# A change to a kernel

A Trainium2 kernel in raw Bass. Each change is traced through the code before it is run; then its result is given, and at the end why.

## The inputs

From the reference program:

~~~python
D_MODEL = 1024
BATCH = 1
SEQ = 256
DEPTH = 2
DEC_BATCH = 8
DEC_SEQ = 1
PAST_LEN = 2048
PAGE_SIZE = 128
PLE_DIM = 256
EPS = 1e-6
ROPE_BASE = 10000.0
CONV_DIM = 512
CONV_WIDTH = 31
CONV_STATE = CONV_WIDTH - 1
RET_HEADS = 4
RET_DK = 128
RET_DV = 256
RET_CHUNK = 128
MLA_HEADS = 8
MLA_Q_LORA = 384
MLA_KV_LORA = 256
MLA_NOPE = 64
MLA_ROPE = 32
MLA_V = 64
MLA_QK = MLA_NOPE + MLA_ROPE
MLA_QBLOCK = 128
D_FF = -(-8 * D_MODEL // (3 * 256)) * 256
IN_SIZES = (2 * CONV_DIM, RET_HEADS * RET_DK, RET_HEADS * RET_DK, RET_HEADS * RET_DV, RET_HEADS * RET_DV,
            MLA_Q_LORA, MLA_KV_LORA, MLA_ROPE, 3 * D_MODEL)
IN_DIM = sum(IN_SIZES)
kernel_name = 'hybrid_conv_retention_mla_decoder_step'
~~~

The reference program's inputs, by name, type and shape:

~~~text
x_prompt: float32 [1, 256, 1024]
x_sample: float32 [8, 1, 1024]
p_prompt: float32 [2, 1, 256, 256]
p_sample: float32 [2, 8, 1, 256]
cache_ckv: float32 [2, 160, 128, 256]
cache_kpe: float32 [2, 160, 128, 32]
state_ret: float32 [2, 8, 4, 128, 256]
state_conv: float32 [2, 8, 30, 512]
page_table: int32 [8, 16]
g_mix: float32 [2, 1024]
w_in: float32 [2, 1024, 7840]
w_dw: float32 [2, 31, 512]
b_dw: float32 [2, 512]
g_cln: float32 [2, 512]
b_cln: float32 [2, 512]
w_conv_out: float32 [2, 512, 1024]
g_rgn: float32 [2, 1024]
w_ret_out: float32 [2, 1024, 1024]
g_qa: float32 [2, 384]
w_uq: float32 [2, 384, 768]
g_qn: float32 [2, 96]
g_kva: float32 [2, 256]
w_uk: float32 [2, 256, 512]
w_uv: float32 [2, 256, 512]
g_kn: float32 [2, 96]
w_mla_out: float32 [2, 512, 1024]
w_out: float32 [2, 1024, 1024]
g_ffn: float32 [2, 1024]
w_gate: float32 [2, 1024, 2816]
w_up: float32 [2, 1024, 2816]
w_down: float32 [2, 2816, 1024]
g_ple: float32 [2, 1024]
w_ple_gate: float32 [2, 1024, 1024]
w_ple_proj: float32 [2, 256, 1024]
~~~

## The kernel

This version passes the check below. Parts that the changes do not touch are left out, as marked.

~~~python
from contextlib import ExitStack
import numpy as np
import concourse.bass as bass
from concourse import mybir
F32 = mybir.dt.float32
F32R = mybir.dt.float32r
I32 = mybir.dt.int32
ALU = mybir.AluOpType
ACT = mybir.ActivationFunctionType
AX = mybir.AxisListType
ds = bass.ds
P = 128
DEPTH, D, TP, NB = 2, 1024, 256, 8
T = TP + NB
KT = D // P
# ... lines 16 to 19 left out
HM, NOPE, ROPE, VD = 8, 64, 32, 64
QK = NOPE + ROPE
QL, KVL = 384, 256
PAST, PAGE = 2048, 128
NT = PAST // PAGE
FF = 2816
FT = FF // P
# ... lines 27 to 31 left out
B0, C0 = {}, {}
NBLK = NCHUNK = 0
for _name, _b, _c in STAGES:
    B0[_name], C0[_name] = NBLK, NCHUNK
    NBLK += _b
    NCHUNK += _c
RING = 4
# ... lines 39 to 48 left out
for _name, _w in (("g_mix", KT), ("g_ffn", KT), ("g_ple", KT), ("w_dw", CT * 32), ("b_dw", CT), ("g_cln", CT),
                  ("b_cln", CT), ("g_rgn", KT), ("g_qa", 3), ("g_kva", 2), ("g_qn", 1), ("g_kn", 1)):
    VEC[_name] = _n
# ... lines 52 to 58 stand in the diff
        base = -(-nc.sbuf_base // 32) * 32
        top = [0]
        names = {}
        def at_offset(name, cols, offset, dt=F32, shape=None):
            names[name] = (offset, cols * 4)
            return nc.alloc_sbuf_tensor_at(name, [P] + (shape or [cols]), dt, offset=base + offset)
        def place(name, shape, dt=F32):
            cols = int(np.prod(shape))
            off = top[0]
            top[0] += -(-cols * 4 // 32) * 32
            return at_offset(name, cols, off, dt, list(shape))
        xT = place("xT", [KT, T])
        h_hi = place("h_hi", [KT, T], F32R)
        h_lo = place("h_lo", [KT, T], F32R)
        w_raw = [place(f"w_raw{r}", [8 * P]) for r in range(RING)]
        w_hi = [place(f"w_hi{r}", [8 * P], F32R) for r in range(RING)]
# ... lines 75 to 78 left out
        pages = place("pages", [NB * NT], I32)
# ... lines 80 to 84 left out
        off_ukt = top[0]
        uk_t = place("uk_t", [HM, 256])
        zt = place("zt", [4, T])
# ... lines 88 to 94 stand in the diff
        qt_hi = place("qt_hi", [NB, 2, HM], F32R)
        qt_lo = place("qt_lo", [NB, 2, HM], F32R)
# ... lines 97 to 105 stand in the diff
        gate = place("gate", [KT, T])
        off_s = top[0]
        s_hi = place("s_hi", [KT, T], F32R)
        s_lo = place("s_lo", [KT, T], F32R)
# ... lines 110 to 115 stand in the diff
        o = off_u
# ... lines 117 to 120 left out
        qk = at_offset("qk", KT * T, o, F32, [KT, T]); o += KT * T * 4
# ... lines 122 to 130 left out
        state = [at_offset(f"state{i}", 1024, off_ukt + 4096 * i, F32, [HR, DV]) for i in range(2)]
# ... lines 132 to 143 stand in the diff
        qa_lo = at_offset("qa_lo", 3 * T, off_s + 3 * T * 4, F32R, [3, T])
        ckvT = at_offset("ckvT", 2 * T, off_s + 6 * T * 4, F32, [2, T])
        km = at_offset("km", HM * T, off_s + 8 * T * 4, F32, [HM, T])
# ... lines 147 to 161 stand in the diff
        assert base + total <= nc.sbuf_usable_end, (base, total, end1, end2, a_end, nc.sbuf_usable_end)
        ctx.enter_context(nc.sbuf_tensor("arena", [P, (base + total - nc.sbuf_base) // 4 + 1], F32))
        bank = [ctx.enter_context(nc.psum_tensor(f"bank{i}", [P, 512], F32)) for i in range(8)]
        DMA = 16
        class Sem:
            def __init__(self, name, per=1, credit=0):
                self.s = ctx.enter_context(nc.semaphore(name))
                self.per, self.credit = per, credit
            def at(self, l, n):
                return l * self.per + (n + self.credit)
        settled = {e: Sem(f"settled_{i}") for i, e in enumerate((nc.sync.engine, nc.gpsimd.engine, nc.tensor.engine, nc.vector.engine))}
        def settle(eng):
            eng.sem_inc(settled[eng.engine].s, 1)
# ... lines 175 to 177 left out
            def one(self):
                self.n += 1
                return 1
# ... lines 181 to 184 left out
        ident = tb("ident", P)
        ones = tb("ones", P)
        tables_loaded = Sem("tables_loaded")
        w_loaded = [Sem(f"w_loaded{r}", 16 * ((NBLK - r + RING - 1) // RING)) for r in range(RING)]
        w_split = Sem("w_split", NBLK, 1)
        w_high = Sem("w_high", NBLK)
        w_begun = Sem("w_begun", NBLK)
        chunk_ready = Sem("chunk_ready", NCHUNK)
        chunk_free = Sem("chunk_free", NCHUNK, 4)
        h_high = Sem("h_high", 3 * KT)
        h_low = Sem("h_low", 3 * KT)
        x_sq = Sem("x_sq", 3 * KT)
        x_sum = Sem("x_sum", 3 * KT)
        x_root = Sem("x_root", 3)
        rstd_ready = Sem("rstd_ready", 3)
        NEXP = 4 + 8 + 24 + FT + 8
        exp_ready = Sem("exp_ready", NEXP)
# ... lines 202 to 242 left out
        gn_root = Sem("gn_root", HR)
# ... lines 244 to 250 stand in the diff
        kvq_sum = Sem("kvq_sum", 2)
# ... lines 252 to 256 left out
        own_stored = Sem("own_stored", 32)
# ... lines 258 to 280 left out
        at_o = Sem("at_o", HM)
# ... lines 282 to 288 stand in the diff
        c_kss = Sem("c_kss", NB)
# ... lines 290 to 308 left out
        t_lat = Sem("t_lat", NB)
        t_fin = Sem("t_fin", NB)
        uvs_ready = Sem("uvs_ready")
        uvs_copied = Sem("uvs_copied")
        mla_high = Sem("mla_high")
        mla_split = Sem("mla_split")
        mix_done = Sem("mix_done", KT)
# ... lines 316 to 321 left out
        p_low = Sem("p_low")
# ... lines 323 to 331 stand in the diff
            sp.dma_start(xT[:, :, :], x_in).then_inc(tables_loaded.s, DMA)
            sp.dma_start(vecs[:, :, :], vec_in).then_inc(tables_loaded.s, DMA)
            sp.dma_start(pages[0:1, :], pages_in).then_inc(tables_loaded.s, DMA)
            sp.wait_ge(tables_loaded.s, 4 * DMA)
            with sp.Fori(0, DEPTH) as l:
# ... lines 337 to 340 left out
                def load_blocks(a, b):
                    whole = (b - a) // RING
                    if whole > 0:
                        with sp.Fori(0, whole) as j:
                            for r in range(RING):
                                load_block(j * RING + (a + r), r, j * RING + (a + r - RING + 1))
                    for n in range(a + whole * RING, b):
                        load_block(n, n % RING, n - RING + 1)
                sp.wait_ge(w_split.s, w_split.at(l, 0))
                sp.dma_start(conv_stage[:, :, :, :], conv_in[ds(l, 1)].rearrange("o p c b w -> (o p) c b w"))\
                    .then_inc(conv_state_loaded.s, DMA)
                for r in range(RING):
                    load_block(r, r, 0)
# ... lines 354 to 360 stand in the diff
                def store_state(b, i):
                    sp.wait_ge(st_new.s, st_new.at(l, b + 1))
                    sp.dma_start(ret_sample_out[ds(l * NB + b, 1)].rearrange("o h d e -> d (o h) e"), state[i][:, :, :])\
                        .then_inc(st_stored[i].s, DMA)
# ... lines 365 to 376 left out
                    sp.wait_ge(st_stored[i].s, st_stored[i].at(l, 64))
# ... lines 378 to 402 stand in the diff
            for i in range(2):
                sp.wait_ge(st_stored[i].s, DEPTH * 64)
            sp.wait_ge(x_final.s, 1)
            sp.dma_start(y_out, xT[:, :, :]).then_inc(y_stored.s, DMA)
            sp.wait_ge(y_stored.s, DMA)
        @block.gpsimd
# ... lines 409 to 432 stand in the diff
            pe.wait_ge(tables_loaded.s, 4 * DMA)
# ... lines 434 to 438 left out
            with pe.Fori(0, DEPTH) as l:
# ... lines 440 to 457 left out
                def stream_chunk(stage, m, kt, rhs, wait_k=None):
                    t0 = m * kt
                    chunk(C0[stage] + m, C0[stage] + m,
                          [(B0[stage] + (t0 + k) // 8, B0[stage] + (t0 + k) // 8, (t0 + k) % 8 * P) for k in range(kt)],
                          rhs, wait_k=wait_k)
                h = (h_hi, h_lo)
                s_ = (s_hi, s_lo)
# ... lines 465 to 471 stand in the diff
                token_sums(0)
# ... lines 473 to 593 left out
                for step in range(HM + 3):
# ... lines 595 to 599 left out
                    if 0 <= hd < HM:
# ... lines 601 to 603 left out
                        mm(bank[4 + hd % 2][0:QK, 0:T], rot, qm[0:QK, hd, :], start=True, stop=True).then_inc(uq_rot.s, 1)
# ... lines 605 to 611 stand in the diff
                    if step < HM:
# ... lines 613 to 648 left out
                for hd in range(HM):
# ... lines 650 to 658 left out
                    if hd:
                        pe.wait_ge(at_oc.s, at_oc.at(l, hd))
                    r = slice(hd % 2 * VD, hd % 2 * VD + VD)
# ... lines 662 to 675 stand in the diff
                            pe.wait_ge(c_ktc.s, c_ktc.at(l, b + 1))
                        elif tp >= 2:
                            pe.wait_ge(c_lo.s, c_lo.at(l, b * 8 + (tp - 1)))
# ... lines 679 to 685 stand in the diff
                    for tp in range(NT // 2):
                        if tp + 1 < NT // 2:
                            turn_pair(tp + 1)
                        pe.wait_ge(c_lo.s, c_lo.at(l, b * 8 + (tp + 1)))
                        if tp == 0:
# ... lines 691 to 697 stand in the diff
                            ins = mm(o, kpeT[:, t // 4, :], q_pe[i][:, t % 4, :], start=False, stop=True)
                            if t == NT - 1:
# ... lines 700 to 709 left out
                def tail_step(tail, step):
# ... lines 711 to 717 left out
                    else:
                        pe.wait_ge(t_p.s, t_p.at(l, b + 1))
                        pe.wait_ge(t_l.s, t_l.at(l, b + 1))
# ... lines 721 to 738 stand in the diff
                for hd in range(HM):
# ... lines 740 to 744 left out
                with pe.Fori(0, 2) as i:
# ... lines 746 to 752 stand in the diff
                with pe.Fori(0, 2 * FT // 4) as i:
                    group("ffn_in", i, h, h_there(1))
# ... lines 755 to 763 left out
        def _(act):
            A = act.activation
            def copy(out, in_, **kw):
                return A(out, in_, ACT.Copy, **kw)
            act.sem_inc(v_copied.s, 1)
# ... lines 769 to 807 stand in the diff
                    copy(v_smp[0:NB, ds(i * 512, 512)], bank[6][0:NB, :]).then_inc(v_copied.s, 1)
# ... lines 809 to 821 left out
                for hd in range(HR):
                    act.wait_ge(ret_o.s, ret_o.at(l, hd + 1))
                    copy(oT[:, 2 * hd:2 * hd + 2, 0:TP], bank[6][:, :].rearrange("p (e t) -> p e t", e=2)).then_inc(ret_oc.s, 1)
                    act.wait_ge(ret_st.s, ret_st.at(l, hd + 1))
# ... lines 826 to 831 stand in the diff
                        act.wait_ge(gn_var.s, gn_var.at(l, hd - 1))
                    e = 2 * (hd % 2)
                    A(et[:, e:e + 2, :], oT[:, 2 * hd:2 * hd + 2, :], ACT.Square).then_inc(gn_sq.s, 1)
# ... lines 835 to 853 left out
# ... lines 854 to 866 stand in the diff
                def head_square(k, buf):
                    if k >= 4:
                        act.wait_ge(hn_done.s, hn_done.at(l, k - 3))
                    A(et[0:QK, k % 4, :], buf, ACT.Square).then_inc(hn_sq.s, 1)
                def head_root(k):
# ... lines 872 to 877 stand in the diff
# ... lines 878 to 909 left out
                for hd in range(HM):
# ... lines 911 to 913 left out
                    copy(ap_t[hd % 2][:, :], bank[6][:, 0:3 * P]).then_inc(at_tc.s, 1)
                    act.wait_ge(at_o.s, at_o.at(l, hd + 1))
                    r = slice(hd % 2 * VD, hd % 2 * VD + VD)
# ... lines 917 to 934 stand in the diff
                        act.wait_ge(c_tr.s, c_tr.at(l, b * 8 + (tp + 1)))
                        copy(ct_hi[tp % 2][:, :, :], bank[4 + tp % 2][:, :].rearrange("p (q k) -> p q k", q=4)).then_inc(c_hi.s, 1)
                    high(0)
                    for tp in range(NT // 2):
                        if tp + 1 < NT // 2:
                            high(tp + 1)
                        for u in range(2):
                            t = 2 * tp + u
                            act.wait_ge(c_kn.s, c_kn.at(l, b * NT + (t + 1)))
                            if t == 0:
                                act.wait_ge(c_kss.s, c_kss.at(l, b + 1))
# ... lines 946 to 951 stand in the diff
                            tail_exp(tail)
                def tail_root(b):
                    act.wait_ge(t_tot.s, t_tot.at(l, b + 1))
                    A(kn_r[:, :, :], kn_r[:, :, :], ACT.Sqrt, scale=1.0 / QK, bias=EPS).then_inc(t_root.s, 1)
                def tail_exp(b):
                    act.wait_ge(t_shift.s, t_shift.at(l, b + 1))
# ... lines 958 to 992 stand in the diff
# ... lines 993 to 997 left out
            tt, stt = v.tensor_tensor, v.scalar_tensor_tensor
            def flat(ap):
# ... lines 1000 to 1006 stand in the diff
                def split_x(w, gain):
                    for k in range(KT):
                        v.wait_ge(h_high.s, h_high.at(l, w * KT + k + 1))
                        stt(h_lo[:, k, :], xT[:, k, :], col(gain, k), h_hi[:, k, :].bitcast(F32), ALU.mult, ALU.subtract)\
                            .then_inc(h_low.s, 1)
                    v.wait_ge(x_root.s, x_root.at(l, w + 1))
                    v.reciprocal(rstd[:, :], rstd[:, :]).then_inc(rstd_ready.s, 1)
                    v.wait_ge(rstd_ready.s, rstd_ready.at(l, w + 1))
# ... lines 1015 to 1162 left out
                        v.tensor_scalar(k_mask[i][0:NB, :], k_smp[0:NB, :], tab[0:NB, ds(b + TAB["ident"], 1)], None, ALU.mult)\
# ... lines 1164 to 1285 left out
                def front(b, i, tail):
                    v.wait_ge(c_ksq.s, c_ksq.at(l, b + 1))
                    v.tensor_reduce(sspe[i][:, :], sq[0][:, :, :].rearrange("p h (a r) -> p (h a) r", r=ROPE), AX.X, ALU.add).then_inc(c_kss.s, 1)
                    def low(tp):
                        v.wait_ge(c_hi.s, c_hi.at(l, b * 8 + (tp + 1)))
                        tt(ct_lo[tp % 2][:, :, :], bank[4 + tp % 2][:, :].rearrange("p (q k) -> p q k", q=4),
                           ct_hi[tp % 2][:, :, :].bitcast(F32), ALU.subtract).then_inc(c_lo.s, 1)
                    low(0)
                    for tp in range(NT // 2):
                        if tp + 1 < NT // 2:
                            low(tp + 1)
                        for u in range(2):
                            t = 2 * tp + u
                            v.wait_ge(c_sq.s, c_sq.at(l, b * NT + (t + 1)))
                            v.tensor_reduce(ssq[i][:, t, :], sq[u][:, :, :], AX.X, ALU.add).then_inc(c_ss.s, 1)
                        if tail is not None and tp in (0, 1, 3, 5, 6, 7):
                            tail_step(tail, (0, 1, 3, 5, 6, 7).index(tp))
                def tail_step(tail, step):
# ... lines 1304 to 1309 left out
                    elif step == 1:
                        v.wait_ge(t_root.s, t_root.at(l, b + 1))
# ... lines 1312 to 1318 stand in the diff
                        v.wait_ge(t_mt.s, t_mt.at(l, b + 1))
                        v.tensor_reduce(small[0:HM, 8:9], bank[2][0:HM, 0:P], AX.X, ALU.max).then_inc(dve_step.s, steps.one())
# ... lines 1321 to 1333 left out
                    else:
                        v.wait_ge(t_lat.s, t_lat.at(l, b + 1))
                        tt(small[:, 56:64], bank[2][:, P + 8:P + 16], small[:, 40:48], ALU.add).then_inc(dve_step.s, steps.one())
                        v.wait_ge(dve_step.s, steps.n)
# ... lines 1338 to 1344 stand in the diff
                            ins = tt(lat[:, c, :, ds(b, 1)].rearrange("p h o -> p (h o)"), small[:, 64 + 8 * c:72 + 8 * c], small[:, 56:64], ALU.mult)
                        ins.then_inc(t_fin.s, 1)
# ... lines 1347 to 1361 stand in the diff
                gates("gate_c")
# ... lines 1363 to 1439 left out
def kernel(x_prompt, x_sample, p_prompt, p_sample, cache_ckv, cache_kpe, state_ret, state_conv, page_table,
# ... lines 1441 to 1444 left out
    A = np.asarray
# ... lines 1446 to 1454 left out
    def layer_stream(l):
# ... lines 1456 to 1460 left out
        uq = A(w_uq[l]).reshape(3, P, HM, QK).transpose(1, 2, 0, 3).reshape(P, HM, 3 * QK)
# ... lines 1462 to 1489 left out
    n_phys = cache_ckv.shape[1]
    arrays = {
# ... lines 1492 to 1495 left out
        "uv": np.stack([A(w_uv[l]).reshape(2, P, 512).transpose(1, 0, 2) for l in L]),
# ... lines 1497 to 1504 stand in the diff
    }
# ... lines 1506 to 1522 left out
~~~

## The check

Each version is built for the chip and then run in the instruction-level simulator with its race detector on. The run must end, and the outputs must be finite and agree with the reference within bounds. A version can fail by a data race, a semaphore race, a deadlock, NaN or inf, wrong values, a read of memory that it has not written, or a refusal by the build. The simulator fills memory that was never written with NaN and refuses most reads of bytes that still belong to an earlier tile. The race detector takes semaphore waits and drains, with what follows from them, as order. Queue order serves between TensorE's matmuls and transposes, except in the row-tile case below; on another engine it does not order a compute instruction's write after an earlier compute instruction's read, whatever the distance. It also counts as data races, when nothing orders them, two engines on one PSUM bank and 32-partition quadrant, reads included; two matmuls from different row tiles of one tiling mode into one bank and quadrant; and two Pool instructions in which different Q7 cores both read or both write the same 16 partitions, the cores being counted from each operand's start partition. A wait on an engine's compute instruction covers its earlier compute instructions. Most reads of SBUF or PSUM bytes last written under another tensor's name are refused, padding included.

## Change 1, to the kernel above

~~~diff
--- before.py
+++ after.py
@@ -52,7 +52,7 @@
     _n += _w
 NVEC = _n
 GAMMA = [1.0 - 2.0 ** (-5.0 - h) for h in range(HR)]
-def build(nc, x_in, p_in, stream, uk_in, uv_in, ukt_in, vec_in, tab_in, ckv_in, kpe_in, pages_in, state_in, conv_in,
+def build(nc, x_in, p_in, stream, uk_in, uv_in, ukt_in, vec_in, tab_in, cache_in, pages_in, state_in, conv_in,
           y_out, ckv_out, kpe_out, ret_prompt_out, ret_sample_out, conv_prompt_out, conv_sample_out):
     ctx = ExitStack()
     with ctx:
@@ -88,7 +88,6 @@
         et = place("et", [4, T])
         rstd = place("rstd", [T])
         rsb = place("rsb", [2, T])
-        p_raw = place("p_raw", [2, T])
         kpe_own = place("kpe_own", [T])
         ckv_own = place("ckv_own", [2, NB])
         own = place("own", [HM, NB])
@@ -97,9 +96,9 @@
         qpe4 = place("qpe4", [NB, HM])
         lat = place("lat", [2, HM, NB])
         small = place("small", [96])
-        q_hi = [place(f"q_hi{i}", [2, HM], F32R) for i in range(2)]
-        q_lo = [place(f"q_lo{i}", [2, HM], F32R) for i in range(2)]
-        q_pe = [place(f"q_pe{i}", [4, HM]) for i in range(2)]
+        q_hi = [place(f"q_hi{i}", [2, HM], F32R) for i in range(3)]
+        q_lo = [place(f"q_lo{i}", [2, HM], F32R) for i in range(3)]
+        q_pe = [place(f"q_pe{i}", [4, HM]) for i in range(3)]
         off_mix = top[0]
         mix = place("mix", [KT, T])
         off_g = top[0]
@@ -110,6 +109,7 @@
         off_u = top[0]
         a_hi = at_offset("a_hi", FT * T, off_g, F32R, [FT, T])
         a_lo = at_offset("a_lo", FT * T, off_g + FT * T * 4, F32R, [FT, T])
+        p_raw = at_offset("p_raw", 2 * T, -(-(off_g + 2 * FT * T * 4) // 32) * 32, F32, [2, T])
         p_hi = at_offset("p_hi", 2 * T, off_s, F32R, [2, T])
         p_lo = at_offset("p_lo", 2 * T, off_s + 2 * T * 4, F32R, [2, T])
         yconv = at_offset("yconv", CT * T, off_mix, F32, [CT, T])
@@ -132,12 +132,20 @@
         sT = [at_offset(f"sT{i}", 384, off_ukh + 1536 * i, F32, [384]) for i in range(2)]
         k_mask = [at_offset(f"k_mask{i}", 512, off_ukh + 3072 + 2048 * i, F32, [512]) for i in range(2)]
         ret_stage = at_offset("ret_stage", 1024, names["zt"][0], F32, [HR, DV])
-        ckv = [at_offset(f"ckv{i}", NT * KVL, off_u + 16384 * i, F32, [NT, KVL]) for i in range(2)]
-        kpe = [at_offset(f"kpe{i}", NT * ROPE, off_u + 32768 + 2048 * i, F32, [NT, ROPE]) for i in range(2)]
-        o = off_u + 36864
+        KV = KVL + ROPE
+        cache = [at_offset(f"cache{i}", NT * KV, (off_u, off_u + NT * KV * 4, off_g)[i], F32, [NT, KV]) for i in range(3)]
+        o = off_u + 2 * NT * KV * 4
         vm = at_offset("vm", 2 * 512, o, F32, [2, 512])
-        sq = [at_offset(f"sq{i}", 512, o + 2048 * i, F32, [HM, 64]) for i in range(2)]
-        end2 = o + 4096
+        sq = [at_offset(f"sq{i}", 512, names["et"][0] + 2048 * i, F32, [HM, 64]) for i in range(2)]
+        o += 4096
+        ssq = [at_offset(f"ssq{i}", NT * HM, o + 512 * i, F32, [NT, HM]) for i in range(3)]
+        sspe = [at_offset(f"sspe{i}", NT, o + 1536 + 64 * i, F32, [NT]) for i in range(3)]
+        kn_r = at_offset("kn_r", NT * HM, o + 1728, F32, [NT, HM])
+        sc = at_offset("sc", NT * HM, o + 2240, F32, [NT, HM])
+        pr = at_offset("pr", NT * HM, o + 2752, F32, [NT, HM])
+        kpeT = at_offset("kpeT", 512, o - 4096, F32, [4, P])
+        kpe_n = at_offset("kpe_n", 512, o - 2048, F32, [NT, ROPE])
+        end2 = o + 3264
         qm = at_offset("qm", HM * T, off_g, F32, [HM, T])
         sqg = at_offset("sqg", 5 * T, off_g, F32, [5, T])
         qa_hi = at_offset("qa_hi", 3 * T, off_s, F32R, [3, T])
@@ -147,15 +155,8 @@
         ap_s = [at_offset(f"ap_s{i}", 384, off_ukh + 1536 * i, F32, [384]) for i in range(2)]
         ap_t = [at_offset(f"ap_t{i}", 384, off_ukh + 3072 + 1536 * i, F32, [384]) for i in range(2)]
         oM = at_offset("oM", 4 * T, names["zt"][0], F32, [4, T])
-        ct_hi = [at_offset(f"ct_hi{i}", 512, off_s + 4096 * i, F32R, [4, P]) for i in range(2)]
-        ct_lo = [at_offset(f"ct_lo{i}", 512, off_s + 4096 * i + 2048, F32R, [4, P]) for i in range(2)]
-        kpeT = at_offset("kpeT", 512, off_s + 8192, F32, [4, P])
-        o = off_g
-        ssq = [at_offset(f"ssq{i}", NT * HM, o + 512 * i, F32, [NT, HM]) for i in range(2)]
-        sspe = [at_offset(f"sspe{i}", NT, o + 1024 + 64 * i, F32, [NT]) for i in range(2)]
-        kn_r = at_offset("kn_r", NT * HM, o + 1152, F32, [NT, HM])
-        sc = at_offset("sc", NT * HM, o + 1664, F32, [NT, HM])
-        pr = at_offset("pr", NT * HM, o + 2176, F32, [NT, HM])
+        ct_hi = [at_offset(f"ct_hi{i}", 512, off_ukt + 4096 * i, F32R, [4, P]) for i in range(2)]
+        ct_lo = [at_offset(f"ct_lo{i}", 512, off_ukt + 4096 * i + 2048, F32R, [4, P]) for i in range(2)]
         cv_hi, cv_lo = s_hi, s_lo
         a_end = off_g + 2 * FT * T * 4
         total = max(end1, end2, a_end)
@@ -244,7 +245,8 @@
         gn_y = Sem("gn_y", HR)
         gn_high = Sem("gn_high", HR)
         gn_low = Sem("gn_low", HR)
-        mla_w_loaded = Sem("mla_w_loaded", 48)
+        mla_w_loaded = Sem("mla_w_loaded", 32)
+        p_loaded = Sem("p_loaded", 16)
         ukt_loaded = Sem("ukt_loaded", 16)
         kvq_act = Sem("kvq_act", 5)
         qa_low = Sem("qa_low")
@@ -282,7 +284,8 @@
         at_oc = Sem("at_oc", HM)
         uk_high = Sem("uk_high")
         uk_low = Sem("uk_low")
-        ck_loaded = [Sem(f"ck_loaded{i}", 4 * 32 * NT) for i in range(2)]
+        ck_loaded = [Sem(f"ck_loaded{i}", 16 * NT * ((NB - i + 2) // 3)) for i in range(3)]
+        c_kst = Sem("c_kst", NB)
         c_kt = Sem("c_kt", NB)
         c_ktc = Sem("c_ktc", NB)
         c_ksq = Sem("c_ksq", NB)
@@ -323,9 +326,11 @@
         x_final = Sem("x_final")
         dve_step = Sem("dve_step")
         y_stored = Sem("y_stored", 16)
+        SCORES = (6, 7, 3)
         block = ctx.enter_context(nc.Block())
         CUT_RET = (B0["conv_out"] + RING) // RING * RING
         CUT_CACHE = (B0["gate_c"] + RING) // RING * RING
+        CUT_P = B0["ffn_in"] // RING * RING + RING
         @block.sync
         def _(sp):
             sp.dma_start(tab[:, :], tab_in).then_inc(tables_loaded.s, DMA)
@@ -354,7 +359,6 @@
                 load_blocks(RING, CUT_RET)
                 sp.dma_start(uk[:, :, :], uk_in[ds(l, 1)].rearrange("o p c n -> (o p) c n")).then_inc(mla_w_loaded.s, DMA)
                 sp.dma_start(uv[:, :, :], uv_in[ds(l, 1)].rearrange("o p c n -> (o p) c n")).then_inc(mla_w_loaded.s, DMA)
-                sp.dma_start(p_raw[:, :, :], p_in[ds(l, 1)].rearrange("o p c n -> (o p) c n")).then_inc(mla_w_loaded.s, DMA)
                 def load_state(b, i):
                     sp.dma_start(state[i][:, :, :], state_in[ds(l * NB + b, 1)].rearrange("o h d e -> d (o h) e"))\
                         .then_inc(st_loaded[i].s, DMA)
@@ -378,25 +382,32 @@
                 sp.wait_ge(st_o.s, st_o.at(l, NB))
                 sp.dma_start(uk_t[0:NOPE, :, :], ukt_in[ds(l, 1)].rearrange("o p c n -> (o p) c n")).then_inc(ukt_loaded.s, DMA)
                 load_blocks(CUT_RET, CUT_CACHE)
+                n_phys = cache_in.shape[0] // DEPTH
                 def load_cache(b, i):
-                    for t in range(NT):
-                        page = sp.value_load(pages[0:1, ds(b * NT + t, 1)], min_val=0, max_val=ckv_in.shape[0] // DEPTH - 1)
-                        src = page + l * (ckv_in.shape[0] // DEPTH)
-                        sp.dma_start(ckv[i][:, t, :], ckv_in[ds(src, 1)].rearrange("o p c -> (o p) c")).then_inc(ck_loaded[i].s, DMA)
-                        sp.dma_start(kpe[i][:, t, :], kpe_in[ds(src, 1)].rearrange("o p c -> (o p) c")).then_inc(ck_loaded[i].s, DMA)
+                    with sp.Fori(0, NT // 4) as g:
+                        for u in range(4):
+                            page = sp.value_load(pages[0:1, ds(g * 4 + (b * NT + u), 1)], min_val=0, max_val=n_phys - 1)
+                            sp.dma_start(cache[i][:, ds(g * 4 + u, 1), :].rearrange("p t c -> p (t c)"),
+                                         cache_in[ds(page + l * n_phys, 1)].rearrange("o p c -> (o p) c")).then_inc(ck_loaded[i].s, DMA)
                 sp.wait_ge(gn_low.s, gn_low.at(l, HR))
                 sp.wait_ge(gn_high.s, gn_high.at(l, HR))
                 sp.wait_ge(ret_stored.s, ret_stored.at(l, DMA))
                 settle(sp)
-                for i in range(2):
-                    load_cache(i, i)
-                with sp.Fori(0, NB // 2 - 1) as j:
-                    for i in range(2):
-                        sp.wait_ge(t_lat.s, t_lat.at(l, j * 2 + (i + 1)))
-                        sp.wait_ge(c_ksq.s, c_ksq.at(l, j * 2 + (i + 1)))
-                        settle(sp)
-                        load_cache(j * 2 + (i + 2), i)
-                load_blocks(CUT_CACHE, NBLK)
+                load_cache(0, 0)
+                load_cache(1, 1)
+                sp.wait_ge(at_oc.s, at_oc.at(l, HM))
+                sp.wait_ge(own_stored.s, own_stored.at(l, 32))
+                settle(sp)
+                load_cache(2, 2)
+                for b in range(3, NB):
+                    sp.wait_ge(t_lat.s, t_lat.at(l, b - 2))
+                    sp.wait_ge(c_ksq.s, c_ksq.at(l, b - 2))
+                    settle(sp)
+                    load_cache(b, b % 3)
+                load_blocks(CUT_CACHE, CUT_P)
+                sp.wait_ge(t_fin.s, t_fin.at(l, NB))
+                sp.dma_start(p_raw[:, :, :], p_in[ds(l, 1)].rearrange("o p c n -> (o p) c n")).then_inc(p_loaded.s, DMA)
+                load_blocks(CUT_P, NBLK)
             sp.wait_ge(conv_stored.s, DEPTH * 32)
             sp.wait_ge(ret_stored.s, DEPTH * DMA)
             sp.wait_ge(own_stored.s, DEPTH * 32)
@@ -409,24 +420,15 @@
         def _(pool):
             pool.sem_inc(w_split.s, 1)
             with pool.Fori(0, DEPTH) as l:
-                def cut(n, turn, r):
-                    ld = w_loaded[r]
-                    pool.wait_ge(ld.s, turn * DMA + ld.at(l, DMA))
-                    settle(pool)
-                    pool.tensor_copy(w_hi[r][:, :], w_raw[r][:, :]).then_inc(w_high.s, 1)
+                def cut_low(n, r):
                     pool.wait_ge(w_high.s, w_high.at(l, n + 1))
                     pool.tensor_tensor(w_lo[r][:, :], w_raw[r][:, :], w_hi[r][:, :].bitcast(F32), ALU.subtract)\
                         .then_inc(w_split.s, 1)
-                pool.wait_ge(chunk_free.s, chunk_free.at(l, 0))
-                for r in range(RING):
-                    cut(r, 0, r)
-                with pool.Fori(1, NBLK // RING) as j:
+                with pool.Fori(0, NBLK // RING) as j:
                     for r in range(RING):
-                        pool.wait_ge(w_begun.s, w_begun.at(l, j * RING + (r - RING + 2)))
-                        cut(j * RING + r, j, r)
+                        cut_low(j * RING + r, r)
                 for n in range(NBLK // RING * RING, NBLK):
-                    pool.wait_ge(w_begun.s, w_begun.at(l, n - RING + 2))
-                    cut(n, n // RING, n % RING)
+                    cut_low(n, n % RING)
         @block.tensor
         def _(pe):
             mm = pe.matmul
@@ -465,7 +467,7 @@
                 def token_sums(w):
                     for k in range(KT):
                         pe.wait_ge(x_sq.s, x_sq.at(l, w * KT + k + 1))
-                        mm(bank[4][:, 0:T], ones, et[:, k % 4, :], start=k == 0, stop=k == KT - 1).then_inc(x_sum.s, 1)
+                        mm(bank[4][:, 0:T], ones, (et if k < 4 else zt)[:, k % 4, :], start=k == 0, stop=k == KT - 1).then_inc(x_sum.s, 1)
                 def h_there(w):
                     return lambda k: pe.wait_ge(h_low.s, h_low.at(l, w * KT + k + 1))
                 pe.wait_ge(chunk_free.s, chunk_free.at(l, 0))
@@ -605,7 +607,7 @@
                     hd = step - 3
                     if hd >= 0:
                         head_sum(hd, bank[6 + hd % 2])
-                pe.wait_ge(mla_w_loaded.s, mla_w_loaded.at(l, 48))
+                pe.wait_ge(mla_w_loaded.s, mla_w_loaded.at(l, 32))
                 pe.wait_ge(q_roped.s, q_roped.at(l, HM))
                 pe.wait_ge(ckv_ready.s, ckv_ready.at(l, 1))
                 for step in range(HM + 2):
@@ -662,14 +664,14 @@
                     mm(bank[7][r, 0:TP], vm[:, 0, hd * VD:hd * VD + VD], ap_t[hd % 2][:, 0:TP], start=True, stop=False)
                     mm(bank[7][r, P:TP], vm[:, 1, hd * VD:hd * VD + VD], ap_t[hd % 2][:, TP:TP + P], start=False, stop=True)\
                         .then_inc(at_o.s, 1)
-                def front(b, i, tail):
+                def front(b, i, tail, turn):
                     ck = ck_loaded[i]
-                    turn = b // 2 if isinstance(b, int) else tail[2]
-                    pe.wait_ge(ck.s, turn * (32 * NT) + ck.at(l, 32 * NT))
+                    pe.wait_ge(ck.s, ck.at(l, (turn + 1) * (DMA * NT)))
+                    pe.wait_ge(c_kst.s, c_kst.at(l, b + 1))
                     if tail is not None:
                         pe.wait_ge(c_lo.s, c_lo.at(l, b * 8))
                     for g in range(4):
-                        ins = pe.transpose(bank[5][:, g * P:g * P + P], kpe[i][:, 4 * g:4 * g + 4, :].rearrange("p t r -> p (t r)"), ident)
+                        ins = pe.transpose(bank[5][:, g * P:g * P + P], kpe_n[:, 4 * g:4 * g + 4, :].rearrange("p t r -> p (t r)"), ident)
                     ins.then_inc(c_kt.s, 1)
                     def turn_pair(tp):
                         if tp == 1:
@@ -679,7 +681,7 @@
                         for u in range(2):
                             for c in range(2):
                                 q = 2 * u + c
-                                ins = pe.transpose(bank[4 + tp % 2][:, q * P:q * P + P], ckv[i][:, 2 * tp + u, c * P:c * P + P], ident)
+                                ins = pe.transpose(bank[4 + tp % 2][:, q * P:q * P + P], cache[i][:, 2 * tp + u, c * P:c * P + P], ident)
                         ins.then_inc(c_tr.s, 1)
                     turn_pair(0)
                     pe.wait_ge(c_q.s, c_q.at(l, b + 1))
@@ -691,7 +693,7 @@
                             pe.wait_ge(c_ktc.s, c_ktc.at(l, b + 1))
                         for u in range(2):
                             t = 2 * tp + u
-                            o = bank[6 + i][:, t * HM:t * HM + HM]
+                            o = bank[SCORES[i]][:, t * HM:t * HM + HM]
                             for c in range(2):
                                 q = 2 * u + c
                                 three(o, (ct_hi[tp % 2][:, q, :], ct_lo[tp % 2][:, q, :]), (q_hi[i][:, c, :], q_lo[i][:, c, :]), c == 0, False)
@@ -721,18 +723,18 @@
                         mm(bank[2][:, P + 8:P + 16], ones, small[:, 48:56], start=True, stop=True)
                         for c in range(2):
                             for t in range(NT):
-                                ins = mm(bank[3][:, c * HM:c * HM + HM], ckv[i][:, t, c * P:c * P + P], pr[:, t, :],
+                                ins = mm(bank[2][:, P + 16 + c * HM:P + 24 + c * HM], cache[i][:, t, c * P:c * P + P], pr[:, t, :],
                                          start=t == 0, stop=t == NT - 1)
                         ins.then_inc(t_lat.s, 1)
                 pe.wait_ge(chunk_free.s, chunk_free.at(l, C0["gate_c"]))
                 pe.wait_ge(at_tc.s, at_tc.at(l, HM))
                 pe.wait_ge(at_oc.s, at_oc.at(l, HM))
                 pe.wait_ge(uk_low.s, uk_low.at(l, 1))
-                front(0, 0, None)
-                with pe.Fori(0, NB // 2 - 1) as j:
-                    front(j * 2 + 1, 1, (j * 2, 0, j))
-                    front(j * 2 + 2, 0, (j * 2 + 1, 1, j + 1))
-                front(NB - 1, 1, (NB - 2, 0, NB // 2 - 1))
+                front(0, 0, None, 0)
+                with pe.Fori(0, 2) as j:
+                    for u in range(3):
+                        front(j * 3 + (u + 1), (u + 1) % 3, (j * 3 + u, u), j + (u + 1) // 3)
+                front(NB - 1, 1, (NB - 2, 0), 2)
                 for step in range(3):
                     tail_step((NB - 1, 1), step)
                 pe.wait_ge(t_fin.s, t_fin.at(l, NB))
@@ -746,7 +748,7 @@
                     group("gate_c", i, h)
                 pe.wait_ge(mla_split.s, mla_split.at(l, 1))
                 for m in range(KT):
-                    stream_chunk("mla_out", m, 4, (cv_hi, cv_lo))
+                    stream_chunk("mla_out", m, 4, (s_hi[:, 4:8, :], s_lo[:, 4:8, :]))
                 with pe.Fori(0, 2) as i:
                     group("w_out", i, s_, lambda k: pe.wait_ge(mix_low.s, mix_low.at(l, k + 1)))
                 token_sums(1)
@@ -769,39 +771,54 @@
             act.wait_ge(tables_loaded.s, 4 * DMA)
             act.wait_ge(q_pe_zeroed.s, 1)
             with act.Fori(0, DEPTH) as l:
+                def cut(j, n_static):
+                    r = n_static % RING
+                    if n_static >= RING:
+                        act.wait_ge(w_begun.s, w_begun.at(l, j * RING + (n_static - RING + 2)))
+                    ld = w_loaded[r]
+                    act.wait_ge(ld.s, ld.at(l, j * DMA + (n_static // RING + 1) * DMA))
+                    copy(w_hi[r][:, :], w_raw[r][:, :]).then_inc(w_high.s, 1)
                 def split_x(w, gain, there):
                     for k in range(KT):
                         there(k)
                         copy(h_hi[:, k, :], xT[:, k, :], scale=col(gain, k)).then_inc(h_high.s, 1)
-                        if k >= 4:
-                            act.wait_ge(x_sum.s, x_sum.at(l, w * KT + k - 3))
-                        A(et[:, k % 4, :], xT[:, k, :], ACT.Square).then_inc(x_sq.s, 1)
+                        A((et if k < 4 else zt)[:, k % 4, :], xT[:, k, :], ACT.Square).then_inc(x_sq.s, 1)
                     act.wait_ge(x_sum.s, x_sum.at(l, (w + 1) * KT))
                     A(rstd[:, :], bank[4][:, 0:T], ACT.Sqrt, scale=1.0 / D, bias=EPS).then_inc(x_root.s, 1)
-                def exps(stage, i, slots):
+                def exps(stage, i, slots, cuts=True):
                     for r in slots:
+                        if cuts:
+                            cut(i, B0[stage] + r + 3)
                         act.wait_ge(chunk_free.s, chunk_free.at(l, i * 4 + (C0[stage] + r + 1)))
                         A(et[:, r, :], zt[:, r, :], ACT.Exp, scale=-1.0).then_inc(exp_ready.s, 1)
                 act.wait_ge(vec_ready.s, vec_ready.at(l, 1))
-                split_x(0, "g_mix", lambda k: None)
+                act.wait_ge(chunk_free.s, chunk_free.at(l, 0))
+                split_x(0, "g_mix", lambda k: cut(0, k) if k < 3 else None)
                 act.wait_ge(conv_state_loaded.s, conv_state_loaded.at(l, DMA))
                 copy(u_smp[:, :, :, 0:30], conv_stage[:, :, :, :]).then_inc(conv_state_placed.s, 1)
                 for c in range(CT):
                     ins = A(yconv[:, c, :], tb("rope_c", T), ACT.Identity, scale=0.0, bias=col("b_dw", c))
                 ins.then_inc(conv_biased.s, 1)
                 with act.Fori(0, 2) as i:
-                    exps("glu", i, (1, 3))
+                    for r in (1, 3):
+                        cut(i, B0["glu"] + r + 2)
+                        exps("glu", i, (r,))
                 act.wait_ge(u_ready.s, u_ready.at(l, 1))
                 copy(conv_new[:, :, :, :], u_smp[:, :, :, 1:31]).then_inc(conv_new_ready.s, 1)
                 act.wait_ge(conv_new_ready.s, conv_new_ready.at(l, 1))
                 act.dma_start(conv_sample_out[ds(l, 1)].rearrange("o p c b w -> (o p) c b w"), conv_new[:, :, :, :]).then_inc(conv_stored.s, DMA)
                 act.dma_start(conv_prompt_out[ds(l, 1)].rearrange("o p c w -> (o p) c w"), u_ext[:, :, TP:TP + 30]).then_inc(conv_stored.s, DMA)
+                with act.Fori(0, 2) as i:
+                    for r in range(4):
+                        cut(i, B0["qk"] + r + 3)
                 act.wait_ge(k_turned.s, k_turned.at(l, 1))
                 for hd in range(HR):
                     for c in range(2):
                         copy(k_nat[:, c, hd * P:hd * P + P], bank[4 + c][:, hd * P:hd * P + P], scale=tb("kdec", 1, c * HR + hd))
                 copy(k_smp[0:NB, :], bank[6][0:NB, :]).then_inc(k_copied.s, 1)
                 with act.Fori(0, 2) as i:
+                    for r in range(4):
+                        cut(i, B0["v"] + r + 3)
                     act.wait_ge(v_turned.s, v_turned.at(l, i + 1))
                     for c in range(2):
                         copy(v_nat[:, c, ds(i * 512, 512)], bank[4 + c][:, :])
@@ -826,6 +843,8 @@
                     copy(ret_stage[:, hd, :], bank[7][:, 0:DV]).then_inc(ret_stc.s, 1)
                 act.wait_ge(ret_stc.s, ret_stc.at(l, HR))
                 act.dma_start(ret_prompt_out[ds(l, 1)].rearrange("o h d e -> d (o h) e"), ret_stage[:, :, :]).then_inc(ret_stored.s, DMA)
+                for n in range(B0["conv_out"], B0["gate_b"]):
+                    cut(0, n + 3)
                 def gn_square(hd):
                     act.wait_ge(gn_c.s, gn_c.at(l, hd + 1))
                     if hd >= 2:
@@ -854,13 +873,18 @@
                 gn_hi(3)
                 with act.Fori(0, 2) as i:
                     exps("gate_b", i, range(4))
+                with act.Fori(0, 2) as i:
+                    for r in range(4):
+                        cut(i, B0["ret_out"] + r + 3)
                 for m in range(5):
+                    cut(0, B0["kvq"] + m + 3)
                     act.wait_ge(chunk_free.s, chunk_free.at(l, C0["kvq"] + m + 1))
                     z = zt[:, (0, 1, 2, 3, 0)[m], :]
                     ins = A(sqg[:, m, :], z, ACT.Square)
                     if m < 3:
                         ins = copy(qa_hi[:, m, :], z, scale=col("g_qa", m))
                     ins.then_inc(kvq_act.s, 1)
+                cut(0, B0["kvq"] + 5 + 3)
                 for n, width in enumerate((QL, KVL)):
                     act.wait_ge(kvq_sum.s, kvq_sum.at(l, n + 1))
                     A(rsb[:, n, :], bank[4 + n][:, 0:T], ACT.Sqrt, scale=1.0 / width, bias=EPS).then_inc(kvq_root.s, 1)
@@ -872,6 +896,8 @@
                     act.wait_ge(hn_sum.s, hn_sum.at(l, k + 1))
                     A(et[0:QK, k % 4, :], bank[6 + k % 2][0:QK, 0:T], ACT.Sqrt, scale=1.0 / QK, bias=EPS).then_inc(hn_root.s, 1)
                 for step in range(HM + 2):
+                    if step in (0, 3, 6):
+                        cut(0, B0["uq"] + step // 3 + 3)
                     if step < HM:
                         act.wait_ge(q_roped.s, q_roped.at(l, step + 1))
                         head_square(step, qm[0:QK, step, :])
@@ -917,18 +943,23 @@
                     copy(oM[r, hd // 2, 0:TP], bank[7][r, 0:TP]).then_inc(at_oc.s, 1)
                 act.wait_ge(own_stored.s, own_stored.at(l, 32))
                 copy(uk_hi[:, :, :], uk[:, :, :]).then_inc(uk_high.s, 1)
-                def front(b, i, tail, turn):
+                def gather_rope(b, i, turn):
+                    ck = ck_loaded[i]
+                    act.wait_ge(ck.s, ck.at(l, (turn + 1) * (DMA * NT)))
+                    if not isinstance(b, int) or b:
+                        act.wait_ge(c_ksq.s, c_ksq.at(l, b))
+                    copy(kpe_n[:, :, :], cache[i][:, :, KVL:KV]).then_inc(c_kst.s, 1)
+                def front(b, i, tail, follows):
                     copy(q_hi[i][:, :, :], qt_hi[:, ds(b, 1)].rearrange("p o c h -> p (o c) h").bitcast(F32))
                     copy(q_lo[i][:, :, :], qt_lo[:, ds(b, 1)].rearrange("p o c h -> p (o c) h").bitcast(F32))
                     for r in range(4):
                         rows = slice(r * ROPE, r * ROPE + ROPE)
                         ins = copy(q_pe[i][rows, r, :], qpe4[rows, ds(b, 1), :].rearrange("p o h -> p (o h)"))
                     ins.then_inc(c_q.s, 1)
-                    ck = ck_loaded[i]
-                    act.wait_ge(ck.s, turn * (32 * NT) + ck.at(l, 32 * NT))
                     if tail is not None:
                         act.wait_ge(c_ss.s, c_ss.at(l, b * NT))
-                    A(sq[0][:, :, :].rearrange("p h n -> p (h n)"), kpe[i][:, :, :].rearrange("p t r -> p (t r)"), ACT.Square).then_inc(c_ksq.s, 1)
+                    act.wait_ge(c_kst.s, c_kst.at(l, b + 1))
+                    A(sq[0][:, :, :].rearrange("p h n -> p (h n)"), kpe_n[:, :, :].rearrange("p t r -> p (t r)"), ACT.Square).then_inc(c_ksq.s, 1)
                     act.wait_ge(c_kt.s, c_kt.at(l, b + 1))
                     copy(kpeT[:, :, :], bank[5][:, :].rearrange("p (g k) -> p g k", g=4)).then_inc(c_ktc.s, 1)
                     def high(tp):
@@ -946,6 +977,8 @@
                             elif t >= 2 or tail is not None:
                                 act.wait_ge(c_ss.s, c_ss.at(l, b * NT + (t - 1)))
                             A(sq[u][:, :, :], bank[u][:, :].rearrange("p (h n) -> p h n", h=HM), ACT.Square).then_inc(c_sq.s, 1)
+                        if tp == 4 and follows is not None:
+                            gather_rope(b + 1, (i + 1) % 3, follows)
                         if tail is not None and tp == 0:
                             tail_root(tail)
                         if tail is not None and tp == 5:
@@ -958,35 +991,50 @@
                     A(pr[:, :, :], sc[:, :, :], ACT.Exp, scale=ATT_SCALE)
                     A(small[:, 40:48], small[:, 32:40], ACT.Exp, scale=ATT_SCALE).then_inc(t_p.s, 1)
                 act.wait_ge(qt_low.s, qt_low.at(l, 1))
+                gather_rope(0, 0, 0)
                 front(0, 0, None, 0)
-                with act.Fori(0, NB // 2 - 1) as j:
-                    front(j * 2 + 1, 1, j * 2, j)
-                    front(j * 2 + 2, 0, j * 2 + 1, j + 1)
-                front(NB - 1, 1, NB - 2, NB // 2 - 1)
+                with act.Fori(0, 2) as j:
+                    for u in range(3):
+                        front(j * 3 + (u + 1), (u + 1) % 3, j * 3 + u, j + (u + 2) // 3)
+                front(NB - 1, 1, NB - 2, None)
                 tail_root(NB - 1)
                 tail_exp(NB - 1)
                 act.wait_ge(uvs_ready.s, uvs_ready.at(l, 1))
                 copy(oM[:, :, TP:T], bank[4][:, 0:4 * NB].rearrange("p (q b) -> p q b", q=4)).then_inc(uvs_copied.s, 1)
                 act.wait_ge(uvs_copied.s, uvs_copied.at(l, 1))
-                copy(cv_hi[:, 0:4, :], oM[:, :, :]).then_inc(mla_high.s, 1)
+                copy(s_hi[:, 4:8, :], oM[:, :, :]).then_inc(mla_high.s, 1)
                 with act.Fori(0, 2) as i:
                     exps("gate_c", i, range(4))
-                act.wait_ge(mix_done.s, mix_done.at(l, KT))
                 for k in range(KT):
+                    if k % 2 == 0:
+                        cut(0, B0["mla_out"] + k // 2 + 3)
+                    act.wait_ge(mix_done.s, mix_done.at(l, k + 1 if k < 4 else KT))
                     copy(s_hi[:, k, :], mix[:, k, :]).then_inc(mix_high.s, 1)
-                split_x(1, "g_ffn", lambda k: act.wait_ge(chunk_free.s, chunk_free.at(l, C0["w_out"] + k + 1)))
+                def out_there(k):
+                    cut(0, B0["w_out"] + k + 3)
+                    act.wait_ge(chunk_free.s, chunk_free.at(l, C0["w_out"] + k + 1))
+                split_x(1, "g_ffn", out_there)
                 with act.Fori(0, 2 * FT // 4) as i:
                     exps("ffn_in", i, (0,))
                     for u in range(2):
+                        cut(i, B0["ffn_in"] + 2 * u + 1 + 3)
                         act.wait_ge(ffn_a.s, ffn_a.at(l, i * 2 + (u + 1)))
                         copy(a_hi[:, ds(i * 2 + u, 1), :].rearrange("p o t -> p (o t)"), zt[:, 2 * u, :]).then_inc(ffn_high.s, 1)
                         if u == 0:
                             exps("ffn_in", i, (2,))
-                split_x(2, "g_ple", lambda k: act.wait_ge(chunk_free.s, chunk_free.at(l, C0["ffn_out"] + k + 1)))
-                act.wait_ge(mla_w_loaded.s, mla_w_loaded.at(l, 48))
+                def down_there(m):
+                    for n in range(-(-m * FT // 8), -(-(m + 1) * FT // 8)):
+                        cut(0, B0["ffn_out"] + n + 3)
+                    act.wait_ge(chunk_free.s, chunk_free.at(l, C0["ffn_out"] + m + 1))
+                split_x(2, "g_ple", down_there)
+                act.wait_ge(p_loaded.s, p_loaded.at(l, DMA))
                 copy(p_hi[:, :, :], p_raw[:, :, :]).then_inc(p_high.s, 1)
-                with act.Fori(0, 2) as i:
-                    exps("ple_gate", i, range(4))
+                for r in range(KT):
+                    n = B0["ple_gate"] + r + 3
+                    if n < NBLK:
+                        cut(0, n)
+                    act.wait_ge(chunk_free.s, chunk_free.at(l, C0["ple_gate"] + r + 1))
+                    A(et[:, r % 4, :], zt[:, r % 4, :], ACT.Exp, scale=-1.0).then_inc(exp_ready.s, 1)
         @block.vector
         def _(v):
             steps = Steps()
@@ -1000,7 +1048,7 @@
                 return ap.rearrange("p o t -> p (o t)")
             v.wait_ge(tables_loaded.s, 4 * DMA)
             v.sem_inc(chunk_free.s, 4)
-            for i in range(2):
+            for i in range(3):
                 ins = v.memset(q_pe[i][:, :, :], 0.0)
             ins.then_inc(q_pe_zeroed.s, 1)
             with v.Fori(0, DEPTH) as l:
@@ -1312,7 +1360,7 @@
                         v.reciprocal(kn_r[:, :, :], kn_r[:, :, :]).then_inc(dve_step.s, steps.one())
                         v.wait_ge(dve_step.s, steps.n)
                         v.wait_ge(c_sc.s, c_sc.at(l, b + 1))
-                        tt(sc[:, :, :], bank[6 + i][:, 0:NT * HM].rearrange("p (t h) -> p t h", t=NT), kn_r[:, :, :], ALU.mult).then_inc(dve_step.s, steps.one())
+                        tt(sc[:, :, :], bank[SCORES[i]][:, 0:NT * HM].rearrange("p (t h) -> p t h", t=NT), kn_r[:, :, :], ALU.mult).then_inc(dve_step.s, steps.one())
                         v.wait_ge(dve_step.s, steps.n)
                         v.tensor_reduce(small[:, 0:8], sc[:, :, :].rearrange("p t h -> p h t"), AX.X, ALU.max).then_inc(t_mx.s, 1)
                     elif step == 2:
@@ -1338,7 +1386,7 @@
                         v.reciprocal(small[:, 56:64], small[:, 56:64]).then_inc(dve_step.s, steps.one())
                         v.wait_ge(dve_step.s, steps.n)
                         for c in range(2):
-                            stt(small[:, 64 + 8 * c:72 + 8 * c], small[:, 40:48], ckv_own[:, c, ds(b, 1)], bank[3][:, c * HM:c * HM + HM],
+                            stt(small[:, 64 + 8 * c:72 + 8 * c], small[:, 40:48], ckv_own[:, c, ds(b, 1)], bank[2][:, P + 16 + c * HM:P + 24 + c * HM],
                                       ALU.mult, ALU.add).then_inc(dve_step.s, steps.one())
                         v.wait_ge(dve_step.s, steps.n)
                         for c in range(2):
@@ -1347,15 +1395,15 @@
                 steps_restart()
                 front(0, 0, None)
                 steps_restart()
-                with v.Fori(0, NB // 2 - 1) as j:
-                    front(j * 2 + 1, 1, (j * 2, 0))
-                    front(j * 2 + 2, 0, (j * 2 + 1, 1))
+                with v.Fori(0, 2) as j:
+                    for u in range(3):
+                        front(j * 3 + (u + 1), (u + 1) % 3, (j * 3 + u, u))
                     steps_restart()
                 front(NB - 1, 1, (NB - 2, 0))
                 for step in range(6):
                     tail_step((NB - 1, 1), step)
                 v.wait_ge(mla_high.s, mla_high.at(l, 1))
-                tt(cv_lo[:, 0:4, :], oM[:, :, :], cv_hi[:, 0:4, :].bitcast(F32), ALU.subtract).then_inc(mla_split.s, 1)
+                tt(s_lo[:, 4:8, :], oM[:, :, :], s_hi[:, 4:8, :].bitcast(F32), ALU.subtract).then_inc(mla_split.s, 1)
                 steps_restart()
                 v.wait_ge(mla_split.s, mla_split.at(l, 1))
                 settle(v)
@@ -1497,8 +1545,7 @@
         "ukt": np.stack([A(w_uk[l]).reshape(KVL, HM, NOPE).transpose(2, 1, 0) for l in L]),
         "vec": np.stack([vectors(l) for l in L]).transpose(1, 0, 2),
         "tab": constants(),
-        "ckv": A(cache_ckv).reshape(DEPTH * n_phys, PAGE, KVL),
-        "kpe": A(cache_kpe).reshape(DEPTH * n_phys, PAGE, ROPE),
+        "cache": np.concatenate([A(cache_ckv), A(cache_kpe)], 3).reshape(DEPTH * n_phys, PAGE, KVL + ROPE),
         "pages": A(page_table).reshape(1, NB * NT),
         "state": A(state_ret).reshape(DEPTH * NB, HR, DK, DV),
         "conv": A(state_conv).reshape(DEPTH, NB, TAPS - 1, CT, P).transpose(0, 4, 3, 1, 2),
~~~

### Trace

1. The hunks in order.
 - `build` takes one `cache_in`; `p_raw` moves behind `a_lo`; `q_hi/q_lo/q_pe` become three.
 - `cache[0..2]` sit at off_u, off_u+18432 and off_g; `sq` goes onto `et`; `ssq`, `sspe`, `kn_r`, `sc`, `pr`, `kpeT`, `kpe_n` go above `vm`; `ct_hi/ct_lo` go onto off_ukt.
 - Semaphores: `mla_w_loaded` 32, `p_loaded`, three `ck_loaded`, `c_kst`.
 - SP: `load_cache` through a Fori, three slots, `p_raw` loaded late.
 - Pool keeps only `cut_low`; ACT gains `cut`.
 - PE: `token_sums` alternates `et`/`zt`; `front` uses `kpe_n`, SCORES (6,7,3); latents go to bank[2].
 - ACT: cuts, `gather_rope`, `s_hi[:, 4:8]`, late `p_hi`. DVE: matching indices.

2. `ck_loaded` counts. Per layer slot i receives (NB-i+2)//3 batches: i=0 gives 10//3=3 (b=0,3,6), i=1 gives 9//3=3 (1,4,7), i=2 gives 8//3=2 (2,5). Each is 16 DMAs of 16, so 256, matching `16 * NT * (...)`. PE turns: b=0 turn 0; b=j*3+u+1 has j+(u+1)//3: b=1 0, b=2 0, b=3 (u=2) 1, b=4 1, b=5 1, b=6 2, b=7 explicit 2. All equal b//3. ACT: front(b) passes `follows` for b+1: front(0) 0; front(j*3+u+1) gathers j*3+u+2 with j+(u+2)//3: b+1=2 gives 0, 3 gives 1, 4 gives 1, 5 gives 1, 6 gives 2, 7 gives 2. Closed.

3. Are `ck_loaded` waits ambiguous when batches share a semaphore? Batch b+3 is issued only after `t_lat` for b, and PE waited for b's full 256 before that. Only one batch is in flight per slot. Closed.

4. Slot reuse. Loading b waits t_lat.at(l,b-2), so batch b-3 has its latents, and c_ksq.at(l,b-2), so front(b-3) reached its square; the gather precedes that square through `c_kst`. PE transposes of slot b-3 precede its latent matmuls. Closed.

5. Does the SP order deadlock? The loads for b=3..7 wait on `t_lat` before `load_blocks(CUT_CACHE, CUT_P)`. The weights needed before the MLA fronts are those below CUT_CACHE, as before. ACT's `cut` is new: before the fronts ACT must not wait for an unloaded block. CUT_CACHE = (B0["gate_c"]+4)//4*4, hence at least gate_c+1 blocks are loaded. The `uq` cuts at step 0,3,6 take B0["uq"]+3..5. If `uq` has 3 blocks (24 t-steps over 8 heads of 3), these are gate_c+0..2. With B0["gate_c"] mod 4 equal to 0, CUT_CACHE is gate_c+4; mod 1 gives +3; mod 2 gives +2; mod 3 gives +1. The last cut needs gate_c+2, so mod 0 or 1 is needed.

6. The block counts follow from the cuts: glu 8, qk 8, v 8, conv_out n, gate_b 8, ret_out 8, kvq kt 8 with 5 chunks plus the extra `+5`, which makes kvq 6 blocks (768 columns padded, or 672 over 6 tiles). The stages in `cut` order: glu, qk, v, conv_out, gate_b, ret_out, kvq, uq, gate_c. Conv_out has KT chunks of CT=4 tiles, 32 tiles or 4 blocks. Sum before gate_c: 8+8+8+4+8+8+6+3=53. So mod 1 and CUT_CACHE=56: blocks 0..55, while the last uq cut is 50+2+3=55. It is loaded. The load of 55 into slot 3 needs `w_split` of block 51, n-RING+1=52 with credit; block 51 is uq's second, cut in the kvq loop at m=4. B0["uq"]=50: the kvq final cut takes 44+8=52, step 0 takes 53, step 3 takes 54, step 6 takes 55. Each needs `w_begun` n-4+2 counts, i.e. block n-3 begun: 53 needs block 50 begun, PE's uq start. The stage order is inferred from the cut sequence; its table is left out.

7. The cut formula: `j * RING + (n_static - RING + 2)` means block n-3 begun, hence block n-4 finished by queue order. In exps, block B0+r+3 is cut before the wait for chunk r. PE starts chunk r needing block B0+r only. `cut` for r waits for B0+r to begin, which needs its `w_split`, from a cut three earlier. Closed. Prologue: split_x(0) cuts 0,1,2; glu cuts i*4+B0+r+2 for r=1,3 and +3: 3,4,5,6. Continuous: qk starts at 8+3=11 after glu's last 4+6=10. For conv_out: 24+3..27+3, then gate_b 28+3. Continuous.

8. Coverage downstream. gate_c 53..60 cuts 56..63; mla_out is 32 tiles, 4 blocks, base 61, cut 64..67; w_out base 65, cut 68..75; ffn_in base 73, 44 chunks. In ffn_in `exps("ffn_in", i, (0,))` cuts 73+0+3, then +4, then slot 2 cuts +5, then u=1 cuts +6. Per i four blocks, 11 trips: 76..119. ffn_out base 117, 176 tiles, 22 blocks, down_there cuts ceil(m*22/8).. : 120..141. ple_gate base 139: cuts 142.. while n<NBLK. If more stages follow ple_gate, the visible cuts stop at base+10. Eight chunks cover 142..149; NBLK 147 if ple_gate is last, or larger with a PLE projection of 8 chunks of 2 tiles, 2 blocks, which gives 149. The last n is 139+7+3=149, guarded. `NBLK` 149 gives blocks to 148. Both are covered.

9. down_there deadlock: for m=0 cuts n=0,1,2 (ceil(22/8)=3), i.e. 120..122, where 122 needs block 119 begun. Chunk 0 uses blocks 117..119 (22 tiles: 0..21, third block index 2). 119 begins within chunk 0. For m=1, n=3..5 needs up to block 122 begun: tiles 22..43 reach block index 5, which is 122. Last m=7: n=20,21 needs 138, index 21. Closed. mla_out: cut for k//2 needs block 61+k//2 begun. At k=6 it is 64; PE's mla_out runs without needing mix_low. `mla_out` chunk results need DVE's mix and `chunk_free`, ahead of `w_out`. Closed.

10. `s_hi[:, k, :]` for k<4 is now written after mix_done k+1, while mla_out reads s_hi[:, 4:8]; for k>=4 it waits for KT, when mla_out has been consumed. s_lo is DVE's, with its lines left out; it follows `mix_high`, so 4:8 comes after KT too. `mla_high`'s copy into s_hi[4:8]: earlier readers precede it.

11. `cache[2]` at off_g covers 18432 bytes, overlapping gate (8448) and s_hi (8448, to 16896) plus 1536 of s_lo. s_hi[4:8] lies at 12672..16896 from off_g, and s_lo[4:8] beyond 21120. s_hi's write as MLA output follows `t_fin` through uvs_ready, so cache[2] (b=5) is done. Before loading, `qm`, `ckvT`, `km` are in this region: qm ends at off_g+8448, qa_hi from off_s, ckvT at off_s+6336, km at off_s+8448. SP waits `at_oc` HM and own_stored 32, after the heads' attention. Does q^T preparation (qt_hi) still read qm? `qt_low` lines are left out; the own score also reads qm. at_oc HM only covers what ACT and its predecessors did; own_stored covers the own-token stores. Left-out lines decide this.

12. `sq` on `et`: two 2048-byte tiles in et's 4224 bytes. Earlier et uses, the head roots' writes among them, are done before the fronts; later exps("gate_c") writes et after DVE's reductions. ACT's first gate_c exp to et follows mla_high, after uvs_ready, after t_fin. Closed. `sq` is written under its own name before being read.

13. ct on off_ukt: uk_t (8192 bytes assuming [8,256]) and `zt` next. ct spans 8192 bytes, exactly uk_t, so zt/oM is untouched. uk_t's readers are the PE qt matmuls, before `qt_low`, on which ACT waits before fronts. The next layer's state loads rest on unchanged ordering by layer end. Closed.

14. `kpeT` at o-4096 is vm's first half, `kpe_n` the second. ACT's `gather_rope(0)` writes kpe_n over vm: PE's last vm read is at_o HM, and ACT waited for at_o before its copy. `kpeT` likewise. kpe_n's next write waits `c_ksq` b, the square of front(b-1), by ACT itself; but PE transposes also read kpe_n. ACT waited `c_kt` of that front before gathering at tp==4. Closed. kpe_n is [NT, ROPE] =512 columns, fine.

15. Does `c_kst` cause a cycle? PE front(b+1) waits c_kst b+2, produced at ACT's tp 4 of front b, before PE has tp 5..7 products needed? ACT's gather waits the load of b+1 and `c_ksq`, which ACT's own Square raised earlier in front b. Load b+1=3 needs t_lat 1, from PE's tail 0 inside front(1), before front(2). Closed.

16. Bank 2 now holds the latents at P+16..P+31. Step 1's total at P+8 uses start=True, then the latent groups start=True in the same bank; groups c=0 then c=1 are sequential, each complete. Clearing bits keeps data. DVE reads of P+8 and of the latents follow `t_lat`. The next tail's writes to bank[2] follow DVE's reads through left-out step waits; previously bank[2] P+8 was read in the same last step, but the bank[3] reads are two steps later in DVE. The next PE tail step 0 transposes t_mx, and t_mx follows DVE's final step in order, so it is covered. SCORES slot 2 in bank 3 is `c_sc`-ordered, and the previous latents no longer use it.

17. `token_sums` on zt: is zt still being read at split_x(1)/(2)? For k>=4 ACT writes zt[0..3] where w_out chunk results may be in use. out_there(k) waits chunk_free for chunk k, meaning DVE consumed its product. w_out results go straight to xT; gate_c's zt readers were done before mix. At w=2, zt's last ffn_in reader is the a_lo subtraction itself, and down_there's `chunk_free` waits cover it. At layer start, w=0, `chunk_free.at(l,0)` covers the previous ple_gate chunks, whereas DVE's last ple read of zt, the xT update after the chunk's release, comes before `vec_ready`, on which ACT waits first. et at w: et[k] with k<4 is written after gate exps were consumed. Closed from the printed waits as far as they go.

18. `p_raw` lies behind a_lo, at off_g+2*FT*T*4 = 46464 bytes up; SP loads after t_fin NB. Does it overlap cache[1], vm, pr? off_u is above off_g by gate plus s_hi, s_lo at least 25344, so off_u+36864 ≈ 62208; p_raw spans 46464..48576, inside cache[1] (43776..62208). Cache[1] last holds b=7, read before t_fin 8. But `a_end = off_g + 2 * FT * T * 4` omits p_raw; end2 is 69568, so the total covers it. Next layer's first writer there is ACT's `v_nat` copy, and it follows p_high: ACT's and DVE's reads of p_raw both come before the `vec_ready` on which ACT waits at layer start. Closed. SP waiting t_fin before CUT_P blocks: CUT_P=73//4*4+4=76, load up to 75; loads before need only cuts up to 71, past the fronts anyway. Block 75's predecessor 71 is w_out, cut at out_there(3), whose chunks need no p_raw. Closed.

19. Weighing: counts, ring coverage and bank use all close. The riskiest access is `load_cache(2, 2)` over `qm`/`km`, closed by `sp.wait_ge(at_oc.s, at_oc.at(l, HM))` with `own_stored`, save for left-out readers. Forecast: it passes.

Verdict before the run: it passes the check (chance of passing: 66 in 100).

### Result

The version passed the check.

## Why change 1 passed

A near version failed with a data race:

~~~text
RaceCondition: Single-core race (core 0)
READ(kpe_n_139) without proper synchronization with prior op WRITE(kpe_n_139) which is Activation instruction #264, but this READ is only synchronized with Activation instructions through #261.
Prior Instruction I-8278 : ACT Activation wait:S[ck_loaded0]>=R[Activation_tmp_8275] out=[dt.float32@kpe_n_139_set:[[512, 128], [1, 512]]] in=[dt.float32@cache0_123_set+256:[[4608, 128], [288, 16], [1, 32]], 0, 1, 0] func=ActivationFunctionType.Copy  update:S[c_kst]++1
[cut]
~~~

From that version to this one (the hunks that bear on the fault; 6 others are left out):

~~~diff
--- before.py
+++ after.py
@@ -961,4 +959,5 @@
                     if tail is not None:
                         act.wait_ge(c_ss.s, c_ss.at(l, b * NT))
+                    act.wait_ge(c_kst.s, c_kst.at(l, b + 1))
                     A(sq[0][:, :, :].rearrange("p h n -> p (h n)"), kpe_n[:, :, :].rearrange("p t r -> p (t r)"), ACT.Square).then_inc(c_ksq.s, 1)
                     act.wait_ge(c_kt.s, c_kt.at(l, b + 1))
~~~

The most fragile spot is ACT reading back its own staging copy. `gather_rope` ends with `copy(kpe_n[:, :, :], cache[i][:, :, KVL:KV]).then_inc(c_kst.s, 1)`, and `front` then squares `kpe_n` on the same engine. Between them stand only six copies for b=0, and queue order does not make an ACT read see an earlier ACT write. The stated check gives queue order only between TensorE instructions.

What keeps it right is `act.wait_ge(c_kst.s, c_kst.at(l, b + 1))` directly before the Square. The near version lacked that line. Its message names the write: an Activation Copy to kpe_n from cache0 that waits on ck_loaded0 and increments c_kst, instruction #264. The unordered read is synchronized only through #261. The message does not print the reader. By elimination it is the Square: the only other reads of `kpe_n` are the PE transposes, which wait on `c_kst` in change 1, and the printed hunk that bears on the fault adds a wait on ACT alone.

The other direction also holds. The next gather waits `c_ksq`, and ACT has waited `c_kt` in `front` before the gather at `tp == 4`, so PE's transposes are done.

The rule comes from the check and the message. The Trainium skill (VectorE page) also reports stale reads between two consecutive instructions of one engine with no semaphore; there one intervening VectorE op removed them, so it does not measure this case with six copies between.

On a chip. No chip run of this version is shown, and a pass in the simulator leaves that open.

The trace in hindsight. Step 14 handled `kpe_n`, but it tested only the overwrite direction and PE's reads. It did not test ACT's Square against ACT's own Copy. Step 4 does say that the gather precedes the square through `c_kst`, but only to argue slot reuse; that ACT needs this wait to read its own copy was not said.

Step 6 is false: "Sum before gate_c: 8+8+8+4+8+8+6+3=53". `NEXP` is 4+8+24+22+8=66, while the printed exponentials give 4+8+8+22+8=50. Sixteen further gate chunks exist, likely one block each and before gate_c, making 69. Since 69 and 53 both leave 1 modulo 4, the `CUT_CACHE` conclusion survives; the absolute block numbers in steps 6, 8, 9 and 18, and those from conv_out or gate_b on in step 7, do not. Step 1 is wrong that `kpeT` and `kpe_n` go above `vm`: they lie on it, as step 14 says. Step 16 calls the total at P+8 step 1's, but it stands in the `else` branch of PE's `tail_step`, with the latents.

Steps 6 to 9, 11 and 17 rested on left-out lines. The pass settles the `qm`/`km` doubt of step 11 for the simulator.

To carry over. When a change inserts a staging copy on one engine, check that a wait or an explicit drain orders every reader after it, including a later instruction of the same engine, as well as the overwrite by the next copy.
